# A change to a kernel

A Trainium2 kernel in raw Bass. Each change is traced through the code before it is run; then its result is given, and at the end why.

## The inputs

From the reference program:

~~~python
D_MODEL = 1024
BATCH = 1
SEQ = 512
DEPTH = 1
DEC_BATCH = 1
DEC_SEQ = 64
PAST_LEN = 256
CHUNK = 64
POOL_WIDTH = D_MODEL // 2
POOL_WINDOWS = (2, 4, 8, 16)
N_POOL_GROUPS = len(POOL_WINDOWS)
POOL_GROUP = POOL_WIDTH // N_POOL_GROUPS
POOL_HIST = max(POOL_WINDOWS) - 1
N_HEADS = 4
HEAD_DIM = D_MODEL // (4 * N_HEADS)
V_DIM = 2 * HEAD_DIM
QK_WIDTH = N_HEADS * 2 * HEAD_DIM
ATTN_WIDTH = N_HEADS * V_DIM
PROJ_WIDTH = POOL_WIDTH + 2 * QK_WIDTH + ATTN_WIDTH
MIX_WIDTH = POOL_WIDTH + ATTN_WIDTH
ATTN_SCALE = HEAD_DIM ** -0.5
Q_BLOCK = 128
NEG_INF = -1e30
N_GROUPS = 4
EXPERTS_PER_GROUP = 4
N_EXPERTS = N_GROUPS * EXPERTS_PER_GROUP
TOP_K = 2
D_EXPERT = 256
EPS = 1e-6
kernel_name = "hymba_pool_diffattn_hiermoe_stream_step"
_drawn_inputs = setup_inputs
def setup_inputs(seed: int = 0) -> dict:
    key = jax.random.key(seed)
    ks = jax.random.split(key, 24)
    f32 = jnp.float32
    nrm = lambda k, shape, s: jax.random.normal(k, shape, f32) * s
    return {
        "x_prompt": nrm(ks[0], (BATCH, SEQ, D_MODEL), 1.0),
        "x_sample": nrm(ks[1], (DEC_BATCH, DEC_SEQ, D_MODEL), 1.0),
        "cache_k": nrm(ks[2], (DEPTH, DEC_BATCH, PAST_LEN, N_HEADS, 2 * HEAD_DIM), 1.0),
        "cache_v": nrm(ks[3], (DEPTH, DEC_BATCH, PAST_LEN, N_HEADS, V_DIM), 1.0),
        "state_pool": nrm(ks[4], (DEPTH, DEC_BATCH, POOL_HIST, POOL_WIDTH), 1.0),
        "g_mix": 1.0 + nrm(ks[5], (DEPTH, D_MODEL), 0.05),
        "w_in": nrm(ks[6], (DEPTH, D_MODEL, PROJ_WIDTH), D_MODEL ** -0.5),
        "w_pool": nrm(ks[7], (DEPTH, N_POOL_GROUPS, POOL_GROUP, POOL_GROUP), POOL_GROUP ** -0.5),
        "pool_scale": 1.0 + nrm(ks[8], (DEPTH, POOL_WIDTH), 0.1),
        "lam_q1": nrm(ks[9], (DEPTH, HEAD_DIM), 0.1),
        "lam_k1": nrm(ks[10], (DEPTH, HEAD_DIM), 0.1),
        "lam_q2": nrm(ks[11], (DEPTH, HEAD_DIM), 0.1),
        "lam_k2": nrm(ks[12], (DEPTH, HEAD_DIM), 0.1),
        "g_subln": 1.0 + nrm(ks[13], (DEPTH, V_DIM), 0.05),
        "w_out": nrm(ks[14], (DEPTH, MIX_WIDTH, D_MODEL), MIX_WIDTH ** -0.5),
        "g_ffn": 1.0 + nrm(ks[15], (DEPTH, D_MODEL), 0.05),
        "w_group": nrm(ks[16], (DEPTH, D_MODEL, N_GROUPS), D_MODEL ** -0.5),
        "b_group": nrm(ks[17], (DEPTH, N_GROUPS), 0.01),
        "w_erouter": nrm(ks[18], (DEPTH, D_MODEL, N_EXPERTS), D_MODEL ** -0.5),
        "b_erouter": nrm(ks[19], (DEPTH, N_EXPERTS), 0.01),
        "w_gate": nrm(ks[20], (DEPTH, N_EXPERTS, D_MODEL, D_EXPERT), D_MODEL ** -0.5),
        "w_up": nrm(ks[21], (DEPTH, N_EXPERTS, D_MODEL, D_EXPERT), D_MODEL ** -0.5),
        "w_down": nrm(ks[22], (DEPTH, N_EXPERTS, D_EXPERT, D_MODEL), D_EXPERT ** -0.5),
        "g_final": 1.0 + nrm(ks[23], (D_MODEL,), 0.05),
    }
def setup_inputs(seed=0):
    import zlib
    import numpy as np
    out = dict(_drawn_inputs(seed))
    spreads = {}
    factors = {'lam_q1': 3.596,
     'lam_k1': 7.303,
     'b_group': 12.313,
     'b_erouter': 8.0,
     'lam_q2': 3.439,
     'lam_k2': 8.0}
    for name, (base, spread) in spreads.items():
        noise = np.random.default_rng([zlib.crc32(name.encode()), seed]).standard_normal(out[name].shape)
        drawn = base * np.exp(spread * noise) if base else spread * noise
        out[name] = __import__('jax').numpy.asarray(drawn.astype(out[name].dtype))
    for name, factor in factors.items():
        out[name] = (out[name] * factor).astype(out[name].dtype)
    return out
~~~

## The kernel

This version passes the check below. Parts that the changes do not touch are left out, as marked.

~~~python
import math
from contextlib import ExitStack
import numpy as np
import concourse.bass as bass
from concourse import mybir
F32 = mybir.dt.float32
F32R = mybir.dt.float32r
BF16 = mybir.dt.bfloat16
I32 = mybir.dt.int32
ALU = mybir.AluOpType
ACT = mybir.ActivationFunctionType
X = mybir.AxisListType.X
DS = bass.ds
P = 128
D = 1024
KC = D // P
N_PROMPT, N_SAMPLE = 512, 64
T = N_PROMPT + N_SAMPLE
NT = 5
PT = N_PROMPT // P
# ... lines 21 to 24 left out
H = 4
HD = 64
VD = 2 * HD
# ... lines 28 to 31 left out
EPS = 1e-6
G, EPG = 4, 4
E = G * EPG
FE = 256
FC = FE // P
NL = G + E
# ... lines 38 to 47 stand in the diff
def rows(t):
    return P if t < PT else N_SAMPLE
def build(nc, x_prompt, x_sample, cache_k, cache_v, state_pool, g_mix, w_in, w_pool, pool_scale,
# ... lines 51 to 54 left out
    with ctx:
        def sb(name, shape, dt=F32):
            return ctx.enter_context(nc.sbuf_tensor(name, shape, dt))
        def sb_both(name, shape):
            with nc.sbuf_tensor(name, shape, F32) as plain:
                pass
            return plain, ctx.enter_context(nc.sbuf_tensor(name + "_r", shape, F32R))
        def sem(name):
            return ctx.enter_context(nc.semaphore(name))
# ... lines 64 to 81 left out
        y_dram = nc.dram_tensor("expert_rows", (NSLOT, D), F32, kind="Internal").ap()
# ... lines 83 to 87 left out
        w_out_sb = region_w[:, :].rearrange("p (f n) -> p f n", f=KC)
        w_out_lo = region_w_r[:, :].rearrange("p (f n) -> p f n", f=KC)
# ... lines 90 to 98 left out
        x2 = region_q[:, 0:NT * D].rearrange("p (t d) -> p t d", t=NT)
# ... lines 100 to 122 left out
        otok = region_t[:, 1024:1536]
# ... lines 124 to 134 left out
        yst = region_x[:, 2048:4096].rearrange("p (b d) -> p b d", b=2)
        slot_to_token = region_x[:, D:D + NT * P].rearrange("p (t s) -> p t s", t=NT)
        w_hi_extra = sb("w_hi_extra", [P, D], F32R)
        w_out_hi = [*(region_a_r[:, f * D:(f + 1) * D] for f in range(H)), ring0_r[:, 4096:5120], ring0_r[:, 5120:6144],
                    region_x_r[:, 3072:4096], w_hi_extra[:, :]]
        y1 = [mix[:, t * D:(t + 1) * D] for t in range(PT)] + [region_v[:, 2048:3072]]
        y2 = [region_w[:, 6144:7168], region_w[:, 7168:8192]] + [ring0[:, t * D:(t + 1) * D] for t in range(3)]
        gfin = region_k[:, 0:D]
        ident = sb("ident", [P, P])
        iota_row = sb("iota_row", [P, P])
# ... lines 145 to 161 left out
        rs = sb("rs", [P, 3, NT])
        negm = sb("negm", [P, 2, 2])
        psums = sb("psums", [P, NT, H, 2])
        coef = sb("coef", [P, 2])
        oss = sb("oss", [P, NT, H])
        osc = sb("osc", [P, 4, H])
        rev = sb("rev", [P, 4])
        tokv = sb("tokv", [P, NT, 2], BF16)
        idx = sb("idx", [P, 2], I32)
# ... lines 171 to 178 stand in the diff
        jrow = sb("jrow", [P, MAXOV])
        jbase = sb("jbase", [P, MAXOV])
        ovoff = sb("ovoff", [P, 2 * NT])
        ovw = sb("ovw", [P, 2, NT])
        slot_tok = sb("slot_tok", [P, 1])
        wmain = sb("wmain", [P, 2, NT])
        fix = sb("fix", [P, HIST])
        scratch = [0]
        def rt(*shape):
            n = int(np.prod(shape))
# ... lines 189 to 191 left out
            if len(shape) == 1:
                return a
            names = "abcd"[:len(shape)]
# ... lines 195 to 214 left out
        ps = ctx.enter_context(nc.psum_tensor("ps", [P, 8, 512], F32))
# ... lines 216 to 221 left out
        w_in_loaded = sems("w_in_loaded", 3)
        w_hi_ready = sem("w_hi_ready")
        w_lo_ready = sem("w_lo_ready")
# ... lines 225 to 230 stand in the diff
        xres_loaded = sems("xres_loaded", NT)
        ring_loaded = sems("ring_loaded", RING)
        gfin_loaded = sem("gfin_loaded")
# ... lines 234 to 266 left out
        o_squared = sem("o_squared")
        o_ready = sem("o_ready")
# ... lines 269 to 302 left out
        xg_transposed = sem("xg_transposed")
# ... lines 304 to 309 left out
        down_done = sem("down_done")
        y_evac_act = sem("y_evac_act")
        y_evac_dve = sem("y_evac_dve")
        y_stored = sem("y_stored")
        yst_free = sem("yst_free")
# ... lines 315 to 326 left out
        ov_y_ready = sem("ov_y_ready")
        ov_combine_full = sem("ov_combine_full")
        ov_added = sem("ov_added")
# ... lines 330 to 336 stand in the diff
        out_ready = sem("out_ready")
        out_stored = sem("out_stored")
        wslots_ready = sem("wslots_ready")
        block = ctx.enter_context(nc.Block())
        HALF = T // 2
# ... lines 342 to 345 left out
        def _(sp):
            def load_x(t):
                src = xp[t] if t < PT else xs
                sp.dma_start(xraw[0:rows(t), t % 2, :], src).then_inc(x_loaded[t % 2], 16)
# ... lines 350 to 358 left out
            def load_gate(slot, e, signal=None):
                signal = signal or ring_loaded[slot]
                sp.dma_start(ring[slot][:, 0:WB], wg_v[DS(e, 1)].rearrange("a p n -> (a p) n")).then_inc(signal, 16)
            def load_up(slot, e, signal=None):
                signal = signal or ring_loaded[slot]
                sp.dma_start(ring[slot][:, WB:2 * WB], wu_v[DS(e, 1)].rearrange("a p n -> (a p) n")).then_inc(signal, 16)
            def load_down(slot, e, signal=None):
                signal = signal or ring_loaded[slot]
                sp.dma_start(wd_sb[slot], wd_v[DS(e, 1)].rearrange("a p c n -> (a p) c n")).then_inc(signal, 16)
# ... lines 368 to 392 left out
            def load_w_out(half):
                f = slice(half * H, (half + 1) * H)
                sp.dma_start(w_out_sb[:, f, :], wout_v[:, f, :]).then_inc(w_out_loaded[half], 16)
# ... lines 396 to 408 left out
            for t in range(NT):
                src = xp[t] if t < PT else xs
                sp.dma_start(x2[0:rows(t), t, :], src).then_inc(xres_loaded[t], 16)
# ... lines 412 to 423 left out
            sp.wait_ge(wslots_ready, 1)
            sp.dma_start(gfin, g_final.rearrange("(a d) -> a d", a=1).to_broadcast([P, D])).then_inc(gfin_loaded, 16)
            sp.sem_inc(yst_free, 2)
            def store_rows(i, b, row):
                sp.wait_ge(y_evac_act, i + 2)
                sp.wait_ge(y_evac_dve, i + 2)
                sp.dma_start(y_dram[row, :], yst[:, b, :]).then_inc(y_stored, 16)
            def free_rows(i):
                sp.wait_ge(y_stored, i * 16 + 16)
                sp.sem_inc(yst_free, 1)
            with sp.Fori(0, E // RING - 1) as it:
                for u in range(RING):
                    i = it * RING + u
# ... lines 437 to 443 stand in the diff
            with sp.If(n_ov > 0):
                with sp.Fori(0, MAXOV) as j:
                    with sp.If(j < n_ov):
                        e = sp.value_load(ctl[0:1, DS(j, 1)], min_val=0, max_val=E - 1)
                        load_expert(RING - 1, e, ov_w_loaded)
# ... lines 449 to 456 stand in the diff
        def _(pool):
            made = [0]
            def step(ins):
                made[0] += 1
                ins.then_inc(pool_step, 1)
                pool.wait_ge(pool_step, made[0])
# ... lines 463 to 468 left out
            step(pool.iota(iota_row[:, :], pattern=[[1, P]], base=0, channel_multiplier=0,
# ... lines 470 to 484 left out
            for c in range(KC - V_POOL, KC):
                pool.wait_ge(w_hi_ready, c + 1)
                pool.tensor_tensor(w_in_lo[1][:, c, :], w_in_sb[1][:, c, :], w_in_hi[1][:, c, :].bitcast(F32),
                                   ALU.subtract).then_inc(w_lo_by_pool, 1)
            for t in range(NT):
                pool.wait_ge(v_evac, t + 1)
                dst = vp_v[t] if t < PT else vs_v
                src = v_pr[:, t, :] if t < PT else v_sa[0:N_SAMPLE, 2, :]
                pool.dma_start(dst, src).then_inc(v_stored, 16)
            for t in range(NT):
                pool.wait_ge(ktok_evac, t + 1)
                pool.dma_start(kp_v[t] if t < PT else ks_v, k_st[0:rows(t), t, :]).then_inc(k_stored, 16)
            pool.wait_ge(lam_made, 1)
            pool.partition_broadcast(neglam[:, :], lam_t[0:1, 6:7]).then_inc(lam_spread, 1)
            for g in range(H):
# ... lines 500 to 504 left out
                for lev in range(g + 1):
                    dst = usum[:, lev % 2, :]
                    lo = 2 * shift - 1
                    ins = pool.tensor_tensor(dst[:, lo:EXT], src[:, lo:EXT], src[:, lo - shift:EXT - shift], ALU.add)
                    step(ins)
# ... lines 510 to 515 stand in the diff
            for t in range(NT):
                pool.wait_ge(h2n_ready, t + 1)
                pool.dma_start(h2_dram[t * P:t * P + rows(t), :], h2n[0:rows(t), t % 2, :]).then_inc(h2_stored[t % 2], 16)
# ... lines 519 to 523 left out
            def gather_rows(i):
                pool.wait_ge(idx_ready, i + 1)
                if i >= 2:
                    pool.wait_ge(xg_transposed, i - 1)
                pool.indirect_dma_start(
                    out=xg[:, i % 2, :], out_offset=None, in_=h2_dram,
                    in_offset=bass.IndirectOffsetOnAxis(ap=idx[:, i % 2:i % 2 + 1], axis=0),
# ... lines 531 to 551 stand in the diff
                with pool.Fori(0, MAXOV) as j:
                    with pool.If(j < n_ov):
                        pool.wait_ge(ov_idx_ready, j + 1)
                        pool.sem_inc(ov_gather_begun, 1)
                        pool.indirect_dma_start(
                            out=xg[:, 0, :], out_offset=None, in_=h2_dram,
# ... lines 558 to 563 stand in the diff
        @block.tensor
        def _(pe):
            def transpose_x(t):
                n = rows(t)
# ... lines 568 to 577 left out
            def three_passes(out, lhs_hi, lhs_lo, rhs_hi, rhs_lo, first, last):
# ... lines 579 to 689 left out
            def transpose_o(t):
                m = rows(t)
                pe.wait_ge(o_ready, t + 1)
                for h in range(H):
                    ins = pe.transpose(ps[:, 5 + 2 * (t % 2), h * P:h * P + m], otok[0:m, h * VD:(h + 1) * VD], ident[0:m, 0:m])
                ins.then_inc(oT_full, 1)
            def project_u(n, part):
# ... lines 697 to 700 left out
                for k in range(4 * (n % 2) + 2 * part, 4 * (n % 2) + 2 * part + 2):
# ... lines 702 to 710 left out
            for n in range(UNITS):
                if n + 2 < UNITS:
                    scores(n + 2)
# ... lines 714 to 721 stand in the diff
            pe.wait_ge(exp_done, UNITS)
            pe.wait_ge(aT_evac, UNITS)
            pe.wait_ge(w_pool_loaded, 32)
# ... lines 725 to 734 left out
                    ins = pe.transpose(ps[0:HIST, 6 + b, g * P:(g + 1) * P], ustate[:, b, g, :], ident[:, :])
            ins.then_inc(state_full, 1)
            def project_out(t, half, features):
# ... lines 738 to 744 stand in the diff
                            pe.wait_ge(x2_ready, 2 * (t - 1))
                    if t == 0 and half == 0:
                        pe.wait_ge(pool_evac, 2 if f >= H else H)
# ... lines 748 to 752 left out
                    ins = three_passes(ps[0:n, 2 * (t % 2) + half, :],
                                       mix_hi[:, f, t * P:t * P + n], mix_lo[f][:, t * P:t * P + n],
                                       w_out_hi[f][:, h], w_out_lo[:, f, h], f == H, f == H - 1)
                if features[-1] == H - 1:
                    ins.then_inc(op_full, 1)
            def transpose_h2(t):
                n = rows(t)
# ... lines 760 to 802 left out
            def slot_tokens(b, signal):
                for t in range(NT):
                    ins = pe.matmul(ps[:, 6 + b, 0:2], onehot_all[:, b, t, :], tokv[:, t, :], start=(t == 0), stop=(t == NT - 1))
                ins.then_inc(signal, 1)
            def transpose_rows(b, signal):
# ... lines 808 to 810 left out
                ins.then_inc(signal, 1)
            def gate_up(slot, b, gate_signal, up_signal):
                for w, bank, signal in ((wg_sb[slot], 2, gate_signal), (wu_sb[slot], 3, up_signal)):
# ... lines 814 to 817 left out
                    if signal is not None:
                        ins.then_inc(signal, 1)
            def down(slot, b, signal):
# ... lines 821 to 824 left out
                ins.then_inc(signal, 1)
# ... lines 826 to 831 left out
            def expert(it, u, left):
# ... lines 833 to 840 left out
                pe.wait_ge(ring_loaded[u], it * 48 + 48)
                gate_up(u, b, gate_full, up_full)
                if left is None or left >= 1:
                    pe.wait_ge(xg_loaded[1 - b], it * (8 * RING) + 16 * ((u + 1) // 2 + 1))
# ... lines 845 to 860 left out
            with pe.If(n_ov > 0):
                with pe.Fori(0, MAXOV) as j:
                    with pe.If(j < n_ov):
# ... lines 864 to 873 left out
                        gate_up(RING - 1, 0, None, ov_gate_full)
                        pe.wait_ge(ov_he_ready, j + 1)
                        down(RING - 1, 0, ov_down_done)
                        pe.wait_ge(ov_y_ready, j + 1)
                        for t in range(NT):
                            if t >= 2:
                                pe.wait_ge(ov_added, j * NT + (t - 1))
                            for half in range(2):
                                ins = pe.matmul(ps[0:rows(t), 4 - 2 * (t % 2) + half, :], slot_to_token[:, t, 0:rows(t)],
# ... lines 883 to 888 stand in the diff
                n = rows(t)
                act.wait_ge(x_loaded[t % 2], 16 * (t // 2 + 1))
# ... lines 891 to 894 left out
            def scale_x(t):
                n = rows(t)
                act.wait_ge(x_scale_ready, t + 1)
                act.activation(xn[0:n, t % 2, :], xraw[0:n, t % 2, :], ACT.Copy, scale=rs[0:n, 0, t:t + 1]).then_inc(xn_ready, 1)
            def hT_his(t):
                n = rows(t)
# ... lines 901 to 903 left out
                for k in range(KC):
                    act.activation(hT_hi[:, k, t * P:t * P + n], ps[:, 2 * (t % 2) + k // 4, (k % 4) * P:(k % 4) * P + n],
                                   ACT.Copy, scale=gmix_sb[:, k:k + 1]).then_inc(hT_act, 1)
            def v_out(t):
                n = rows(t)
                act.wait_ge(v_full, t + 1)
                dst = v_pr[:, t, :] if t < PT else v_sa[0:N_SAMPLE, 2, :]
                act.copy(dst, ps[0:n, 4 + t % 2, :]).then_inc(v_evac, 1)
            def w_in_his(j):
                buf = 1 - j % 2
                for c in range(KC if j == 0 else H):
                    part = (slice(None), c, slice(None)) if j == 0 else (slice(None), slice(None), slice(c * P, (c + 1) * P))
# ... lines 916 to 919 left out
                    act.copy(w_in_hi[buf][part], w_in_sb[buf][part]).then_inc(w_hi_ready, 1)
# ... lines 921 to 935 left out
            def head_out(j):
# ... lines 937 to 940 left out
                else:
                    act.activation(qT[:, j - H, 0:HALF], out, ACT.Copy, scale=-SCALE).then_inc(qk_evac_act, 1)
# ... lines 943 to 953 left out
            def w_out_his(c):
# ... lines 955 to 961 left out
                act.copy(w_out_hi[f], w_out_sb[:, f, :]).then_inc(w_out_hi_ready, 1)
# ... lines 963 to 986 left out
            def o_squares(t):
# ... lines 988 to 994 left out
                ins.then_inc(o_squared, 1)
# ... lines 996 to 1023 left out
            for g in range(H):
                act.wait_ge(pool_full, g + 1)
                act.activation(mix_hi[:, g, 0:N_PROMPT], ps[:, g, :], ACT.Copy, scale=pscale[:, g:g + 1]).then_inc(pool_hi_ready, 1)
# ... lines 1027 to 1060 left out
            act.wait_ge(xg_transposed, 1)
# ... lines 1062 to 1065 left out
            def expert(it, u, left):
# ... lines 1067 to 1071 left out
                if left is None or left >= 1:
                    act.wait_ge(xg_transposed, i + 2)
# ... lines 1074 to 1076 left out
                act.wait_ge(down_done, i + 1)
                act.wait_ge(yst_free, i + 1)
                act.copy(yst[:, b, 0:512], ps[:, 4, :]).then_inc(y_evac_act, 1)
            with act.Fori(0, E // RING - 1) as it:
                for u in range(RING):
                    expert(it, u, None)
            for u in range(RING):
                expert(E // RING - 1, u, RING - 1 - u)
            n_ov = act.value_load(ctl[0:1, MAXOV:MAXOV + 1], min_val=0, max_val=MAXOV)
            with act.If(n_ov > 0):
                with act.Fori(0, MAXOV) as j:
                    with act.If(j < n_ov):
                        act.wait_ge(ov_gate_full, j + 1)
                        act.activation(gact[:, 0], ps[:, 2, 0:FE].rearrange("p (c s) -> p c s", c=FC),
                                       ACT.Silu).then_inc(ov_gact_ready, 1)
                    act.nop()
            for t in range(NT):
# ... lines 1094 to 1099 stand in the diff
            def step(ins):
                steps[0] += 1
                ins.then_inc(dve_step, 1)
# ... lines 1103 to 1123 stand in the diff
                step(dve.tensor_scalar(m, ss[0:n, t:t + 1], 1.0 / D, EPS, ALU.mult, ALU.add))
                inverse_root(y, m, tmp, half, signal)
                return y
            def hT_evac(t):
                n = rows(t)
# ... lines 1129 to 1132 left out
                for k in range(KC):
                    if k % 4 == 0:
                        dve.wait_ge(hT_act, KC * t + k + 4)
                    ins = dve.scalar_tensor_tensor(hT_lo[:, k, cols], ps[:, 2 * (t % 2) + k // 4, (k % 4) * P:(k % 4) * P + n],
                                                   gmix_sb[:, k:k + 1], hT_hi[:, k, cols].bitcast(F32), ALU.mult, ALU.subtract)
                ins.then_inc(hT_ready, 1)
            def w_in_los(j, first, last):
                buf = 1 - j % 2
                for c in range(first, last):
                    part = (slice(None), c, slice(None)) if j == 0 else (slice(None), slice(None), slice(c * P, (c + 1) * P))
                    dve.wait_ge(w_hi_ready, c + 1 if j == 0 else KC + (j - 1) * H + c + 1)
                    dve.tensor_tensor(w_in_lo[buf][part], w_in_sb[buf][part], w_in_hi[buf][part].bitcast(F32),
                                      ALU.subtract).then_inc(w_lo_ready, 1)
            def w_out_los(c):
                f = (c + H) % KC
                dve.wait_ge(w_out_hi_ready, c + 1)
                dve.tensor_tensor(w_out_lo[:, f, :], w_out_sb[:, f, :], w_out_hi[f].bitcast(F32),
                                  ALU.subtract).then_inc(w_out_lo_ready, 1)
# ... lines 1151 to 1164 left out
            dve.tensor_reduce(lam_t[:, 0:2], lam_in[:, 0:2, :], X, ALU.add).then_inc(lam_dots, 1)
# ... lines 1166 to 1169 left out
            def head_out(j):
                dve.wait_ge(qk_full, j + 1)
                dst = (kT if j < H else qT)[:, j % H, HALF:T]
# ... lines 1173 to 1185 left out
            dve.tensor_scalar(lam_t[:, 6:7], lam_t[:, 4:5], -LAMBDA_INIT, None, ALU.add).then_inc(lam_made, 1)
# ... lines 1187 to 1189 left out
            def maxima(n):
                t, h = divmod(n, H)
                m, w, b = rows(t), (t + 1) * P if t < PT else PAST + N_SAMPLE, 2 * (n % 2)
# ... lines 1193 to 1198 left out
            def differences(n):
                t, h = divmod(n, H)
                m, w = rows(t), (t + 1) * P if t < PT else PAST + N_SAMPLE
                dve.wait_ge(exp_done, n + 1)
                if n == 0:
                    dve.wait_ge(lam_spread, 1)
                step(dve.reciprocal(coef[0:m, 0:1], psums[0:m, t, h, 1:2]))
                step(dve.scalar_tensor_tensor(coef[0:m, 1:2], psums[0:m, t, h, 0:1], neglam[0:m, :], coef[0:m, 0:1],
# ... lines 1207 to 1225 stand in the diff
                oT = ps[:, 5 + 2 * (t % 2), :].rearrange("p (h q) -> p h q", h=H)[:, :, 0:m]
                dve.wait_ge(oT_full, t + 1)
                if t == 0:
                    dve.wait_ge(k_stored, 16 * NT)
                step(dve.tensor_scalar(mix_hi[:, H:2 * H, cols], oT, gsub[:, 0:1], None, ALU.mult))
                dve.scalar_tensor_tensor(mix_lo_heads[:, :, cols], oT, gsub[:, 0:1], mix_hi[:, H:2 * H, cols].bitcast(F32),
                                         ALU.mult, ALU.subtract).then_inc(oT_evac, 1)
# ... lines 1233 to 1241 left out
            def window_diff(g):
# ... lines 1243 to 1248 left out
                step(dve.tensor_tensor(mixT[:, g, 0:w - 1], fix[:, 0:w - 1], u[:, HIST:HIST + w - 1], ALU.subtract))
                step(dve.scalar_tensor_tensor(mixT[:, g, w - 1:N_PROMPT], s[:, HIST + w - 1:HIST + N_PROMPT], 1.0 / w,
                                              u[:, HIST + w - 1:HIST + N_PROMPT], ALU.mult, ALU.subtract))
                dve.scalar_tensor_tensor(mixT[:, g, N_PROMPT:T], s[:, S0:EXT], 1.0 / w, u[:, S0:EXT],
                                         ALU.mult, ALU.subtract).then_inc(diff_ready, 1)
            maxima(0)
# ... lines 1255 to 1271 stand in the diff
            for g in range(H):
                dve.wait_ge(pool_hi_ready, g + 1)
                dve.scalar_tensor_tensor(mix_lo[g][:, 0:N_PROMPT], ps[:, g, :], pscale[:, g:g + 1], mix_hi[:, g, 0:N_PROMPT].bitcast(F32),
                                         ALU.mult, ALU.subtract).then_inc(pool_evac, 1)
            dve.wait_ge(pool_full, H + 1)
            step(dve.tensor_tensor(mix_hi[:, 0:H, N_PROMPT:T], ps[:, 4, 0:H * N_SAMPLE].rearrange("p (g t) -> p g t", g=H),
                                   wide(pscale[:, :], [P, H, N_SAMPLE]), ALU.mult))
            for g in range(H):
# ... lines 1280 to 1286 stand in the diff
            def residual(t, half):
                n = rows(t)
                c = slice(half * 512, (half + 1) * 512)
                dve.wait_ge(op_full, 2 * t + half + 1)
                dve.wait_ge(xres_loaded[t], 16)
                dve.tensor_tensor(x2[0:n, t, c], ps[0:n, 2 * (t % 2) + half, :], x2[0:n, t, c], ALU.add).then_inc(x2_ready, 1)
            def h2_norm(t):
                n = rows(t)
                dve.wait_ge(x2_squared, 2 * t + 2)
                step(dve.tensor_tensor(ss[0:n, t:t + 1], ss2[0:n, 0, t:t + 1], ss2[0:n, 1, t:t + 1], ALU.add))
                y = row_scale(t)
                dve.tensor_scalar(h2n[0:n, t % 2, :], x2[0:n, t, :], y, None, ALU.mult).then_inc(h2n_ready, 1)
            def h2T_evac(t):
                n = rows(t)
# ... lines 1301 to 1305 left out
            dve.tensor_tensor(wr[:, :, :], wr[:, :, :], wide(gffn_sb[:, :], [P, KC, NL]), ALU.mult).then_inc(wr_scaled, 1)
# ... lines 1307 to 1333 left out
            dve.tensor_tensor(gex, gl, wide(rt1[:, 0, :], T4), ALU.subtract).then_inc(gate_in, 1)
# ... lines 1335 to 1339 left out
            dve.tensor_tensor(rt1[:, 3, :], rt1[:, 1, :], rt1[:, 0, :], ALU.subtract).then_inc(gate_in, 1)
# ... lines 1341 to 1380 left out
            for shift in (1, 2, 4, 8):
                step(dve.tensor_copy(cum[:, 1 - cur, 0:shift], cum[:, cur, 0:shift]))
                step(dve.tensor_tensor(cum[:, 1 - cur, shift:E], cum[:, cur, shift:E], cum[:, cur, 0:E - shift], ALU.add))
                cur = 1 - cur
            incl, start = cum[:, cur, :], cum[:, 1 - cur, :]
            step(dve.tensor_tensor(start, incl, over, ALU.subtract))
            step(dve.tensor_scalar(start, start, float(P), float(E * P - CAP), ALU.mult, ALU.add))
            step(dve.tensor_tensor(start, start, e128[:, :], ALU.subtract))
            dve.wait_ge(h2T_act, NT)
            dve.wait_ge(xg_transposed, 1)
            rows_out(0).then_inc(xT_dve, 1)
            step(dve.tensor_scalar(isov, rank, float(CAP), None, ALU.is_ge))
            over_e = lambda a: a.unsqueeze(1).to_broadcast([P, NT, E])
            step(dve.tensor_tensor(isov, isov, over_e(start), ALU.mult))
            step(dve.tensor_tensor(ylin, rank, isov, ALU.add))
            step(dve.tensor_tensor(ylin, ylin, over_e(e128[:, :]), ALU.add))
            for c in range(2):
                step(dve.tensor_tensor(etmp, m12[:, c], ylin, ALU.mult))
# ... lines 1399 to 1407 stand in the diff
            step(dve.tensor_scalar(ctl[:, 0:MAXOV], jsum[0:1, :], float(E - 1), None, ALU.min))
            dve.tensor_copy(ctl[:, MAXOV:MAXOV + 1], incl[0:1, E - 1:E]).then_inc(routed, 1)
            dve.sem_inc(y_evac_dve, 1)
            def expert(it, u, left):
                i = it * RING + u
                b = u % 2
                if left is None or left >= 2:
                    dve.wait_ge(idx_full, i + 3)
                    dve.wait_ge(xg_loaded[b], it * (8 * RING) + 16 * (u // 2 + 1))
# ... lines 1417 to 1421 left out
                if left is None or left >= 1:
                    dve.wait_ge(xg_transposed, i + 2)
                    rows_out(1 - b).then_inc(xT_dve, 1)
                if left is None or left >= 3:
                    expert_onehot(i + 3, 1 - b).then_inc(onehot_ready, 1)
                dve.wait_ge(down_done, i + 1)
                dve.wait_ge(yst_free, i + 1)
                dve.tensor_copy(yst[:, b, 512:1024], ps[:, 5, :]).then_inc(y_evac_dve, 1)
            with dve.Fori(0, E // RING - 1) as it:
                for u in range(RING):
                    expert(it, u, None)
            for u in range(RING):
                expert(E // RING - 1, u, RING - 1 - u)
            n_ov = dve.value_load(ctl[0:1, MAXOV:MAXOV + 1], min_val=0, max_val=MAXOV)
            dve.wait_ge(idx_full, E)
            dve.wait_ge(onehot_ready, E)
# ... lines 1438 to 1444 stand in the diff
                        def ov_do(ins, n):
                            ins.then_inc(ov_step, 1)
                            dve.wait_ge(ov_step, j * OV_STEPS + n)
                        ov_do(dve.tensor_scalar(ovoff[:, :], yslot_f[:, :, :].rearrange("p c t -> p (c t)"), jbase[:, DS(j, 1)],
                                                None, ALU.subtract), 1)
                        for c in range(2):
                            ins = dve.tensor_tensor(onehot_all[:, c], iota_t, wide(ovoff[:, c * NT:(c + 1) * NT], [P, NT, P]),
                                                    ALU.is_equal)
# ... lines 1453 to 1455 left out
                        offs = ovoff[:, :].rearrange("p (c t) -> p c t", c=2)
                        ov_do(dve.tensor_scalar(ovw[:, :, :], offs, 0.0, None, ALU.is_ge), 2)
                        ov_do(dve.scalar_tensor_tensor(ovw[:, :, :], offs, float(P), ovw[:, :, :], ALU.is_lt, ALU.mult), 3)
                        ov_do(dve.tensor_tensor(ovw[:, :, :], ovw[:, :, :], wtok[:, :, :], ALU.mult), 4)
                        ov_do(dve.tensor_tensor(ovw[:, 0, :], ovw[:, 0, :], ovw[:, 1, :], ALU.add), 5)
                        ov_do(dve.tensor_scalar(slot_tok[:, :], ps[:, 6, 0:1], ps[:, 6, 1:2], float(NOWHERE), ALU.add, ALU.add), 6)
                        for t in range(NT):
                            ins = dve.tensor_scalar(slot_to_token[:, t, :], iota_row[:, :], float(t * P), slot_tok[:, 0:1],
                                                    ALU.add, ALU.is_equal)
                        ov_do(ins, OV_STEPS)
                        dve.wait_ge(ov_transposed, j + 1)
                        dve.tensor_tensor(xT[:, 0], ps[:, 0:2, :].rearrange("p b (k s) -> p (b k) s", k=4),
                                          wide(gffn_sb[:, :], [P, KC, P]), ALU.mult).then_inc(ov_xT_ready, 1)
# ... lines 1469 to 1472 left out
                        dve.tensor_copy(yst[:, 0, :].rearrange("p (b d) -> p b d", b=2), ps[:, 4:6, :]).then_inc(ov_y_ready, 1)
                        for t in range(NT):
                            n, b = rows(t), 4 - 2 * (t % 2)
                            dve.wait_ge(ov_combine_full, j * NT + (t + 1))
                            xt = x2[0:n, t, :].rearrange("p (b d) -> p b d", b=2)
                            dve.scalar_tensor_tensor(xt, ps[0:n, b:b + 2, :], ovw[0:n, 0, t:t + 1], xt,
                                                     ALU.mult, ALU.add).then_inc(ov_added, 1)
# ... lines 1480 to 1507 stand in the diff
        "b_erouter", "w_gate", "w_up", "w_down", "g_final"]
_OUTS = [("y_prompt", (1, N_PROMPT, D)), ("y_sample", (1, N_SAMPLE, D)),
         ("k_prompt", (1, 1, N_PROMPT, H, 2 * HD)), ("v_prompt", (1, 1, N_PROMPT, H, VD)),
         ("pool_prompt", (1, 1, HIST, PW)),
         ("k_sample", (1, 1, N_SAMPLE, H, 2 * HD)), ("v_sample", (1, 1, N_SAMPLE, H, VD)),
# ... lines 1513 to 1523 left out
    for name, shape in _OUTS:
# ... lines 1525 to 1528 left out
~~~

## The check

Each version is built for the chip and then run in the instruction-level simulator with its race detector on. The run must end, and the outputs must be finite and agree with the reference within bounds. A version can fail by a data race, a semaphore race, a deadlock, NaN or inf, wrong values, a read of memory that it has not written, or a refusal by the build. The simulator fills memory that was never written with NaN and refuses most reads of bytes that still belong to an earlier tile.

## Change 1, to the kernel above

~~~diff
--- before.py
+++ after.py
@@ -38,10 +38,11 @@
 CAP = 128
 MAXOV = (2 * T) // (CAP + 1)
 OVK = -(-(T - CAP) // P)
-NSLOT = E * P
+NSLOT = (E - 1) * P
 RING = 4
+SCALED_BY_ACT = (1, 3)
+POOL_TILES = (3, 4)
 NOWHERE = 1024
-EARLY = E - RING + 1
 UNITS = NT * H
 OV_STEPS = 7
 WB = KC * FE
@@ -171,8 +172,7 @@
         ctl = sb("ctl", [1, MAXOV + 1], I32)
         wtok = sb("wtok", [P, 2, NT])
         yslot = sb("yslot", [P, 2, NT], I32)
-        yslot_late = sb("yslot_late", [P, 2, NT], I32)
-        late_f = sb("late_f", [P, 2, NT])
+        w_last = sb("w_last", [P, 2, NT])
         yslot_f = sb("yslot_f", [P, 2, NT])
         rm = sb("rm", [P, NT, E])
         e128 = sb("e128", [P, E])
@@ -225,6 +225,7 @@
         w_lo_by_pool = sem("w_lo_by_pool")
         w_out_hi_ready = sem("w_out_hi_ready")
         w_out_lo_ready = sem("w_out_lo_ready")
+        w_out_lo_by_pool = sem("w_out_lo_by_pool")
         cache_loaded = sem("cache_loaded")
         w_pool_loaded = sem("w_pool_loaded")
         w_out_loaded = sems("w_out_loaded", 2)
@@ -330,7 +331,12 @@
         ov_tile_done = sem("ov_tile_done")
         ov_w_free = sem("ov_w_free")
         ov_gather_begun = sem("ov_gather_begun")
-        early_gathered = sem("early_gathered")
+        last_onehot = sem("last_onehot")
+        rms_ready = sem("rms_ready")
+        scaled = sem("scaled")
+        out_by_pool = sem("out_by_pool")
+        last_full = sem("last_full")
+        combined_by_pool = sem("combined_by_pool")
         y_gathered = sems("y_gathered", NT)
         acc_ready = sem("acc_ready")
         acc_squared = sem("acc_squared")
@@ -437,7 +443,7 @@
                     store_rows(i, u % 2, DS(i * P, P))
                     load_expert(u, i + RING)
                     free_rows(i)
-            for i in range(E - RING, E):
+            for i in range(E - RING, E - 1):
                 store_rows(i, i % 2, slice(i * P, (i + 1) * P))
                 free_rows(i)
             n_ov = sp.value_load(ctl[0:1, MAXOV:MAXOV + 1], min_val=0, max_val=MAXOV)
@@ -449,8 +455,11 @@
                         sp.wait_ge(ov_down_done, j + 1)
                         sp.sem_inc(ov_w_free, 1)
                     sp.nop()
-            for t in range(NT):
-                sp.wait_ge(out_ready, t + 1)
+            for t in (0, 2, 1, 4, 3):
+                if t in SCALED_BY_ACT:
+                    sp.wait_ge(out_by_pool, SCALED_BY_ACT.index(t) + 1)
+                else:
+                    sp.wait_ge(out_ready, t // 2 + 1)
                 sp.dma_start(yp_v[t] if t < PT else ys_v, y2[t][0:rows(t), :]).then_inc(out_stored, 16)
             sp.wait_ge(out_stored, 16 * NT)
         @block.gpsimd
@@ -510,6 +519,10 @@
                     src, shift = dst, 2 * shift
                 pool.tensor_copy(ustate[:, 0, g, :], uext[:, g % 2, N_PROMPT:N_PROMPT + HIST])
                 pool.tensor_copy(ustate[:, 1, g, :], uext[:, g % 2, EXT - HIST:EXT]).then_inc(u_summed, 1)
+                for c in ((), (0,), (1, 2), (3,))[g]:
+                    pool.wait_ge(w_out_hi_ready, c + 1)
+                    pool.tensor_tensor(w_out_lo[:, H + c, :], w_out_sb[:, H + c, :], w_out_hi[H + c].bitcast(F32),
+                                       ALU.subtract).then_inc(w_out_lo_by_pool, 1)
             pool.wait_ge(state_evac, 1)
             pool.dma_start(pool_prompt.rearrange("a b s c -> (a b s) c"), state_out[:, 0, :]).then_inc(state_stored, 16)
             pool.dma_start(pool_sample.rearrange("a b s c -> (a b s) c"), state_out[:, 1, :]).then_inc(state_stored, 16)
@@ -531,21 +544,15 @@
                     bounds_check=T - 1, oob_is_err=False).then_inc(xg_loaded[i % 2], 16)
             for i in range(E):
                 gather_rows(i)
-            def gather_back(t, slots, last_row, signal):
+            pool.wait_ge(wslots_ready, 1)
+            pool.wait_ge(y_stored, 16 * (E - 1))
+            for t in range(NT):
                 n = rows(t)
                 for c, dst in ((0, y1), (1, y2)):
                     pool.indirect_dma_start(
-                        out=dst[t][0:n, :], out_offset=None, in_=y_dram[0:last_row + 1, :],
-                        in_offset=bass.IndirectOffsetOnAxis(ap=slots[0:n, c, t:t + 1], axis=0),
-                        bounds_check=last_row, oob_is_err=False).then_inc(signal, 16)
-            pool.wait_ge(wslots_ready, 1)
-            pool.wait_ge(y_stored, 16 * EARLY)
-            for t in range(NT):
-                gather_back(t, yslot, EARLY * P - 1, early_gathered)
-            pool.wait_ge(early_gathered, 32 * NT)
-            pool.wait_ge(y_stored, 16 * E)
-            for t in range(NT):
-                gather_back(t, yslot_late, NSLOT - 1, y_gathered[t])
+                        out=dst[t][0:n, :], out_offset=None, in_=y_dram,
+                        in_offset=bass.IndirectOffsetOnAxis(ap=yslot[0:n, c, t:t + 1], axis=0),
+                        bounds_check=NSLOT - 1, oob_is_err=False).then_inc(y_gathered[t], 16)
             pool.wait_ge(xg_transposed, E)
             n_ov = pool.value_load(ctl[0:1, MAXOV:MAXOV + 1], min_val=0, max_val=MAXOV)
             with pool.If(n_ov > 0):
@@ -558,6 +565,19 @@
                             in_offset=bass.IndirectOffsetOnAxis(ap=idx[:, 0:1], axis=0),
                             bounds_check=T - 1, oob_is_err=False).then_inc(ov_gathered, 16)
                     pool.nop()
+            pool.wait_ge(last_onehot, 1)
+            for t in POOL_TILES:
+                n = rows(t)
+                pool.wait_ge(y_gathered[t], 32)
+                step(pool.scalar_tensor_tensor(y1[t][0:n, :], y1[t][0:n, :], wmain[0:n, 0, t:t + 1], x2[0:n, t, :],
+                                               ALU.mult, ALU.add))
+                pool.scalar_tensor_tensor(y1[t][0:n, :], y2[t][0:n, :], wmain[0:n, 1, t:t + 1], y1[t][0:n, :],
+                                          ALU.mult, ALU.add).then_inc(combined_by_pool, 1)
+            pool.wait_ge(gfin_loaded, 16)
+            for j, t in enumerate(SCALED_BY_ACT):
+                n = rows(t)
+                pool.wait_ge(scaled, j + 1)
+                pool.tensor_tensor(y2[t][0:n, :], y2[t][0:n, :], gfin[0:n, :], ALU.mult).then_inc(out_by_pool, 1)
             pool.wait_ge(v_stored, 16 * NT)
             pool.wait_ge(k_stored, 16 * NT)
             pool.wait_ge(state_stored, 32)
@@ -714,8 +734,8 @@
                 project_u(n, 0)
                 if n >= 1:
                     weighted_values(n - 1)
-                if n >= 6 and (n - 6) % H == 0:
-                    transpose_o((n - 6) // H)
+                if n >= 7 and n % H == H - 1:
+                    transpose_o(n // H - 1)
                 transpose_a(n)
                 project_u(n, 1)
             weighted_values(UNITS - 1)
@@ -738,7 +758,7 @@
                 n = rows(t)
                 for f in features:
                     if t == 0 and half == 0:
-                        pe.wait_ge(w_out_lo_ready, f - H + 1 if f >= H else f + H + 1)
+                        pe.wait_ge(*((w_out_lo_by_pool, f - H + 1) if f >= H else (w_out_lo_ready, f + 1)))
                     if f == H and half == 0:
                         pe.wait_ge(oT_evac, t + 1)
                         if t >= 2:
@@ -883,6 +903,14 @@
                                                 yst[:, 0, half * 512:(half + 1) * 512], start=True, stop=True)
                             ins.then_inc(ov_combine_full, 1)
                     pe.nop()
+            pe.wait_ge(last_onehot, 1)
+            for t in range(NT):
+                if t >= 2:
+                    pe.wait_ge(acc_ready, t - 1)
+                for half in range(2):
+                    ins = pe.matmul(ps[0:rows(t), 4 - 2 * (t % 2) + half, :], slot_to_token[:, t, 0:rows(t)],
+                                    yst[:, (E - 1) % 2, half * 512:(half + 1) * 512], start=True, stop=True)
+                ins.then_inc(last_full, 1)
         @block.scalar
         def _(act):
             def square_x(t):
@@ -1094,6 +1122,11 @@
                 n = rows(t)
                 act.wait_ge(acc_ready, t + 1)
                 act.activation(y2[t][0:n, :], y1[t][0:n, :], ACT.Square, accum_out=ss[0:n, t:t + 1]).then_inc(acc_squared, 1)
+            act.wait_ge(rms_ready, 1)
+            act.wait_ge(acc_squared, NT)
+            for t in SCALED_BY_ACT:
+                n = rows(t)
+                act.activation(y2[t][0:n, :], y1[t][0:n, :], ACT.Copy, scale=rs[0:n, 0, t:t + 1]).then_inc(scaled, 1)
         @block.vector
         def _(dve):
             steps = [0]
@@ -1103,21 +1136,26 @@
                 dve.wait_ge(dve_step, steps[0])
             def wide(a, shape):
                 return a.unsqueeze(len(a.shape)).to_broadcast(shape)
-            def inverse_root(y, m, tmp, half, signal=None):
+            def root_guess(y, m, tmp, half):
                 dve.tensor_scalar(half, m, -0.5, None, ALU.mult)
                 step(dve.tensor_scalar(tmp.bitcast(I32), m.bitcast(I32), 1, None, ALU.arith_shift_right))
                 step(dve.tensor_scalar(y.bitcast(I32), tmp.bitcast(I32), -1.0, float(0x5F3759DF), ALU.mult, ALU.add))
-                for it in range(3):
-                    if half.shape[-1] == 1:
-                        step(dve.scalar_tensor_tensor(tmp, y, half, y, ALU.mult, ALU.mult))
-                    else:
-                        step(dve.tensor_tensor(tmp, y, y, ALU.mult))
-                        step(dve.tensor_tensor(tmp, tmp, half, ALU.mult))
-                    last = dve.scalar_tensor_tensor(y, tmp, 1.5, y, ALU.add, ALU.mult)
-                    if it == 2 and signal is not None:
-                        last.then_inc(signal, 1)
-                    else:
-                        step(last)
+            def root_step(y, tmp, half, signal=None):
+                if half.shape[-1] == 1:
+                    step(dve.scalar_tensor_tensor(tmp, y, half, y, ALU.mult, ALU.mult))
+                else:
+                    step(dve.tensor_tensor(tmp, y, y, ALU.mult))
+                    step(dve.tensor_tensor(tmp, tmp, half, ALU.mult))
+                last = dve.scalar_tensor_tensor(y, tmp, 1.5, y, ALU.add, ALU.mult)
+                if signal is None:
+                    step(last)
+                else:
+                    last.then_inc(signal, 1)
+            def inverse_root(y, m, tmp, half, signal=None):
+                root_guess(y, m, tmp, half)
+                root_step(y, tmp, half)
+                root_step(y, tmp, half)
+                root_step(y, tmp, half, signal)
             def row_scale(t, signal=None):
                 n = rows(t)
                 m, y, tmp, half = (rs[0:n, 1, t:t + 1], rs[0:n, 0, t:t + 1], rs[0:n, 2, t:t + 1], ovoff[0:n, t:t + 1])
@@ -1207,19 +1245,26 @@
                                               ALU.mult, ALU.mult))
                 dve.scalar_tensor_tensor(prob[0:m, n % 2, 0, 0:w], prob[0:m, n % 2, 1, 0:w], coef[0:m, 1:2],
                                          prob[0:m, n % 2, 0, 0:w], ALU.mult, ALU.add).then_inc(a_ready, 1)
-            def o_norm(t):
+            def o_norm(t, part):
                 m = rows(t)
                 r0, q, fac = osc[0:m, 0, :], osc[0:m, 1, :], osc[0:m, 2, :]
-                step(dve.reciprocal(r0, psums[0:m, t, :, 0]))
-                step(dve.tensor_tensor(q, r0, r0, ALU.mult))
-                dve.wait_ge(o_squared, t + 1)
-                step(dve.tensor_tensor(q, q, oss[0:m, t, :], ALU.mult))
-                step(dve.tensor_scalar(q, q, 1.0 / VD, EPS, ALU.mult, ALU.add))
-                inverse_root(fac, q, osc[0:m, 3, :], ovoff[0:m, NT:NT + H])
-                step(dve.tensor_tensor(fac, fac, r0, ALU.mult))
-                dve.tensor_tensor(otok[0:m, :].rearrange("p (h v) -> p h v", h=H),
-                                  ps[0:m, 5 + 2 * (t % 2), :].rearrange("p (h v) -> p h v", h=H),
-                                  wide(fac, [m, H, VD]), ALU.mult).then_inc(o_ready, 1)
+                tmp, half = osc[0:m, 3, :], ovoff[0:m, NT:NT + H]
+                if part == 0:
+                    step(dve.reciprocal(r0, psums[0:m, t, :, 0]))
+                    step(dve.tensor_tensor(q, r0, r0, ALU.mult))
+                    dve.wait_ge(o_squared, t + 1)
+                    step(dve.tensor_tensor(q, q, oss[0:m, t, :], ALU.mult))
+                    step(dve.tensor_scalar(q, q, 1.0 / VD, EPS, ALU.mult, ALU.add))
+                    root_guess(fac, q, tmp, half)
+                elif part == 1:
+                    root_step(fac, tmp, half)
+                    root_step(fac, tmp, half)
+                else:
+                    root_step(fac, tmp, half)
+                    step(dve.tensor_tensor(fac, fac, r0, ALU.mult))
+                    dve.tensor_tensor(otok[0:m, :].rearrange("p (h v) -> p h v", h=H),
+                                      ps[0:m, 5 + 2 * (t % 2), :].rearrange("p (h v) -> p h v", h=H),
+                                      wide(fac, [m, H, VD]), ALU.mult).then_inc(o_ready, 1)
             def oT_out(t):
                 m = rows(t)
                 cols = slice(t * P, t * P + m)
@@ -1255,17 +1300,16 @@
             for n in range(UNITS):
                 if n + 1 < UNITS:
                     maxima(n + 1)
-                if n >= 7 and (n - 7) % H == 0:
-                    oT_out((n - 7) // H)
+                if n >= 8 and n % H == 0:
+                    oT_out(n // H - 2)
                 if n % H == 2 and n < 4 * H:
                     u_history(n // H)
                 differences(n)
-                if n % H == 1 and n >= H:
-                    o_norm(n // H - 1)
+                if n % H >= 1 and n >= H:
+                    o_norm(n // H - 1, n % H - 1)
                 if n % H == 0 and n >= 8:
                     window_diff((n - 8) // H)
-                if 2 * H <= n < 4 * H and n % 2 == 0:
-                    w_out_los((n - 2 * H) // 2)
+            oT_out(NT - 2)
             window_diff(H - 1)
             for c in range(H, 2 * H):
                 w_out_los(c)
@@ -1280,7 +1324,8 @@
                 ins = dve.scalar_tensor_tensor(mix_lo[g][:, N_PROMPT:T], ps[:, 4, g * N_SAMPLE:(g + 1) * N_SAMPLE],
                                                pscale[:, g:g + 1], mix_hi[:, g, N_PROMPT:T].bitcast(F32), ALU.mult, ALU.subtract)
             ins.then_inc(pool_evac_sample, 1)
-            o_norm(NT - 1)
+            for part in range(3):
+                o_norm(NT - 1, part)
             dve.wait_ge(state_full, 1)
             dve.tensor_copy(state_out[:, :, :], ps[0:HIST, 6:8, :]).then_inc(state_evac, 1)
             oT_out(NT - 1)
@@ -1399,9 +1444,10 @@
                 step(dve.tensor_reduce(yslot_f[:, c, :], etmp, X, ALU.add))
             step(dve.scalar_tensor_tensor(wmain[:, :, :], yslot_f[:, :, :], float(NSLOT), wtok[:, :, :], ALU.is_lt, ALU.mult))
             step(dve.tensor_scalar(yslot[:, :, :], yslot_f[:, :, :], float(NSLOT - 1), None, ALU.min))
-            step(dve.tensor_scalar(late_f[:, :, :], yslot_f[:, :, :], float(EARLY * P), float(NSLOT), ALU.is_lt, ALU.mult))
-            step(dve.scalar_tensor_tensor(late_f[:, :, :], yslot_f[:, :, :], float(NSLOT - 1), late_f[:, :, :], ALU.min, ALU.add))
-            dve.tensor_copy(yslot_late[:, :, :], late_f[:, :, :]).then_inc(wslots_ready, 1)
+            step(dve.tensor_scalar(w_last[:, :, :], yslot_f[:, :, :], float(NSLOT), None, ALU.is_ge))
+            step(dve.scalar_tensor_tensor(w_last[:, :, :], yslot_f[:, :, :], float(E * P), w_last[:, :, :], ALU.is_lt, ALU.mult))
+            step(dve.tensor_tensor(w_last[:, :, :], w_last[:, :, :], wtok[:, :, :], ALU.mult))
+            dve.tensor_tensor(w_last[:, 0, :], w_last[:, 0, :], w_last[:, 1, :], ALU.add).then_inc(wslots_ready, 1)
             step(dve.tensor_tensor(jcmp, incl.unsqueeze(1).to_broadcast([P, MAXOV, E]), wide(jrow[:, :], [P, MAXOV, E]),
                                    ALU.is_le))
             step(dve.tensor_reduce(jsum, jcmp, X, ALU.add))
@@ -1438,7 +1484,7 @@
             dve.wait_ge(xg_loaded[0], 8 * E)
             dve.wait_ge(xg_loaded[1], 8 * E)
             dve.wait_ge(xT_act, E)
-            dve.wait_ge(yst_free, E + 2)
+            dve.wait_ge(yst_free, E + 1)
             with dve.If(n_ov > 0):
                 with dve.Fori(0, MAXOV) as j:
                     with dve.If(j < n_ov):
@@ -1480,28 +1526,47 @@
                         dve.wait_ge(ov_added, (j + 1) * NT)
                         dve.sem_inc(ov_tile_done, 1)
                     dve.nop()
+            dve.wait_ge(xg_transposed, E)
+            dve.wait_ge(wslots_ready, 1)
+            step(dve.tensor_scalar(slot_tok[:, :], ps[:, 7, 0:1], ps[:, 7, 1:2], float(NOWHERE), ALU.add, ALU.add))
+            for t in range(NT):
+                ins = dve.tensor_scalar(slot_to_token[:, t, :], iota_row[:, :], float(t * P), slot_tok[:, 0:1],
+                                        ALU.add, ALU.is_equal)
+            ins.then_inc(last_onehot, 1)
             def combine(t):
                 n = rows(t)
-                dve.wait_ge(early_gathered, 32 * NT)
                 dve.wait_ge(y_gathered[t], 32)
                 step(dve.scalar_tensor_tensor(y1[t][0:n, :], y1[t][0:n, :], wmain[0:n, 0, t:t + 1], x2[0:n, t, :],
                                               ALU.mult, ALU.add))
-                dve.scalar_tensor_tensor(y1[t][0:n, :], y2[t][0:n, :], wmain[0:n, 1, t:t + 1], y1[t][0:n, :],
+                step(dve.scalar_tensor_tensor(y1[t][0:n, :], y2[t][0:n, :], wmain[0:n, 1, t:t + 1], y1[t][0:n, :],
+                                              ALU.mult, ALU.add))
+            def add_last(t):
+                n, b = rows(t), 4 - 2 * (t % 2)
+                dve.wait_ge(last_full, t + 1)
+                if t in POOL_TILES:
+                    dve.wait_ge(combined_by_pool, POOL_TILES.index(t) + 1)
+                acc = y1[t][0:n, :].rearrange("p (b d) -> p b d", b=2)
+                dve.scalar_tensor_tensor(acc, ps[0:n, b:b + 2, :], w_last[0:n, 0, t:t + 1], acc,
                                          ALU.mult, ALU.add).then_inc(acc_ready, 1)
             def finish(tiles):
                 c = slice(tiles[0], tiles[-1] + 1)
                 dve.wait_ge(acc_squared, tiles[-1] + 1)
                 m, y, tmp, half = rs[:, 1, c], rs[:, 0, c], rs[:, 2, c], ovoff[:, c]
                 step(dve.tensor_scalar(m, ss[:, c], 1.0 / D, EPS, ALU.mult, ALU.add))
-                inverse_root(y, m, tmp, half)
+                inverse_root(y, m, tmp, half, rms_ready)
+                dve.wait_ge(rms_ready, 1)
                 for t in tiles:
+                    if t in SCALED_BY_ACT:
+                        continue
                     n = rows(t)
                     dve.scalar_tensor_tensor(y2[t][0:n, :], y1[t][0:n, :], rs[0:n, 0, t:t + 1], gfin[0:n, :],
                                              ALU.mult, ALU.mult).then_inc(out_ready, 1)
             dve.wait_ge(gfin_loaded, 16)
             step(dve.memset(ss[N_SAMPLE:P, NT - 1:NT], 1.0))
             for t in range(NT):
-                combine(t)
+                if t not in POOL_TILES:
+                    combine(t)
+                add_last(t)
             finish(range(NT))
 _INS = ["x_prompt", "x_sample", "cache_k", "cache_v", "state_pool", "g_mix", "w_in", "w_pool", "pool_scale",
         "lam_q1", "lam_k1", "lam_q2", "lam_k2", "g_subln", "w_out", "g_ffn", "w_group", "b_group", "w_erouter",
~~~

### Trace

1. The hunks, in order.
- Constants: `NSLOT` drops from 2048 to 1920, `EARLY` goes, and two tile lists arrive.
- Buffers: `yslot_late` and `late_f` go; `w_last` [P,2,5] fp32 arrives.
- Semaphores: `w_out_lo_by_pool`, `last_onehot`, `rms_ready`, `scaled`, `out_by_pool`, `last_full` and `combined_by_pool` are added; `early_gathered` goes.
- SP: expert 15 is no longer stored, and output stores run in order 0,2,1,4,3.
- Pool: it makes four `w_out_lo` blocks, does one gather pass, combines tiles 3 and 4, and multiplies tiles 1 and 3 by `gfin`.
- PE: `transpose_o` is one unit later, `project_out` waits are split, and final matmuls read `yst[:, 1]` into banks 4,5 / 2,3.
- ACT: it scales tiles 1 and 3.
- DVE: the root is split, `o_norm` has three parts, `oT_out` is later, `w_last` is made, the wait becomes `yst_free` E+1, and there is a last one-hot from bank 7 plus `add_last`.

2. Do the attention moves deadlock? `o_norm(0, part)` runs at n = 5, 6, 7. PE reaches `transpose_o(0)` at n = 7 and waits for `o_ready` 1. Before that signal DVE needs `maxima(8)` and `differences(7)`. Their scores came from `scores(n + 2)` at PE n = 6 and n = 5, so they are already issued. `oT_out(0)` runs at DVE n = 8 after `maxima(9)`, whose scores open PE n = 7. A middle trip: n = 11 gives part 2 of t = 1, `transpose_o(1)`, then `oT_out(1)` at 12. Last: n = 19 gives t = 3, then `oT_out(NT - 2)` after the loop. Every tile appears once and no cycle shows.

3. Is scratch shared across the parts damaged? `osc` and `ovoff[:, 5:9]` hold values from n = 5 to 7. `differences` uses `coef`, and `row_scale` uses columns 0 to 4 of `ovoff`. `otok` is rewritten at n = 11, after `oT_out(0)` waited for `oT_full` 1. For tile 4, `oT_out(3)` precedes. This holds.

4. Does the later `oT_out(3)` collide in bank 7 with the state transposes `ps[0:HIST, 6 + b, ...]`? Formerly `differences(19)` followed it, so `aT_evac` 20 covered it. Now `window_diff(3)`, with `diff_ready` 4, follows it. The pool matmuls between consume the differences, but PE's waits there are left out, so this cannot be settled from the printed code. It is plausibly covered by `diff_ready`.

5. The Pool's `w_out_lo`: g = 1 waits for `w_out_hi_ready` 1, g = 2 for 2 and 3, g = 3 for 4. Could this starve `window_diff`? Formerly DVE needed counts 1 to 4 at n = 8, 10, 12, 14 and ran through, so ACT produces them without DVE passing those units. `window_diff(2)` at n = 16 needs only count 1 before `u_summed` 3. DVE now makes c = 4..7, f = 0..3, raising `w_out_lo_ready` to 1..4. PE waits for `f + 1` there, and for `f - H + 1` on the Pool's semaphore. The counts agree. `w_out_lo` shares the bytes of `w_out_sb`, but each block is overwritten only after its high half is taken.

6. Slots: expert 15 owns 1920..2047. `wmain` is zero from 1920, and `yslot` is clamped to 1919, a row of expert 14, which is stored. `w_last` is `(slot >= 1920)`, then `(slot < 2048) * that`, times `wtok`, summed over two choices. Overflow slots start from `float(E * P - CAP)` plus rank 128 = 2048, so they are excluded. `jbase` is built in lines left out.

7. Gather: the Pool waits for `y_stored` 240 = 16·15 and `wslots_ready`. The old first pass wrote the same destinations after 13 stores, so they are free. `y_gathered[t]` reaches 32, and both combiners wait for it.

8. `yst_free`: SP gives 2, then one per store 0..14, total 17 = E + 1. DVE's last expert needs 16. No deadlock.

9. What did the dropped store carry? `store_rows(15)` waited for `y_evac_act` 17 and `y_evac_dve` 17, and `free_rows(15)` produced `yst_free` 18. DVE's `yst_free, E + 2` therefore covered ACT's copy for expert 15. Now `yst_free` 17 comes from `store_rows(14)`, which waits only for `y_evac_act` 16, satisfied by ACT's copy for expert 14.

10. Follow expert 15. ACT does `act.copy(yst[:, b, 0:512], ps[:, 4, :]).then_inc(y_evac_act, 1)` with b = 1, after `down_done` 16 and `yst_free` 16. DVE copies bank 5 to `yst[:, 1, 512:1024]` itself. DVE then waits for `idx_full`, `onehot_ready`, `xg_loaded`, `xT_act` E, `yst_free` 17, `xg_transposed` E and `wslots_ready`. `xT_act` counts row transposes, whose last is made in ACT's expert 14 (`xg_transposed, i + 2`). None follows ACT's last copy.

11. PE then does `pe.wait_ge(last_onehot, 1)` and for t = 0 a matmul into bank 4 that reads `yst[:, 1, 0:512]`. Is ACT's copy ordered before it? `last_onehot` follows only DVE's work. With n_ov = 0 the overflow chain through `ov_gact_ready` is absent. ACT's next printed signals are `acc_squared`, which follow `acc_ready`, which itself follows this matmul. So no printed path leads from ACT's copy to PE. If no left-out line orders them, the matmul can read the half-written `yst`, and it writes bank 4 while ACT reads bank 4. The Trainium skill's PSUM page names two engines on one bank and quadrant at once a collision.

12. Could a left-out PE line close it? Lines 845 to 860 hold the tail of `expert`, the loops and the `n_ov` load, among others. `down(15)` needs bank 4 free from expert 14, count 16, not 17. A wait for 17 was not needed formerly: in overflow, `down` follows `ov_he_ready`, behind DVE's wait for 18. Such a line is possible but nothing printed points to it.

13. Does n_ov = 0 hold? 1152 assignments over 16 experts average 72 against 128 slots, and the raised biases have spread near 0.1, so overflow is unlikely.

14. Bank 7 as token source: expert 15 has b = 1, so `slot_tokens` wrote `ps[:, 7, 0:2]`, and DVE waited for `idx_full` 16. Overflow uses bank 6 and `yst[:, 0]`. Sound. Banks 2,3 at t = 1 were read before `down_done` 16. For t = 2, `acc_ready` 1 covers `add_last(0)`.

15. The tail: the Pool's second operation waits through `step`, and `combined_by_pool` 1, 2 precede `add_last(3)`, `add_last(4)`. ACT waits for `rms_ready` and `acc_squared` 5 before overwriting `y2`. The Pool waits for `scaled`. SP waits for `out_ready` 1, 2, 3 for tiles 0, 2, 4 and `out_by_pool` 1, 2 for tiles 1, 3. The Pool operands are all in SBUF. These close.

16. The leading finding is a possible lost ordering of ACT's last evacuation: `yst[:, 1, 0:512]` and bank 4 are reached by PE with no printed wait behind `y_evac_act` 17. The values would probably be right in time, since DVE's one-hot work delays PE, but a race detector judges ordering. Step 4 is a lesser possible race. The forecast is a data race, with the left-out PE lines as the remaining doubt.

Verdict before the run: it fails with a data race (chance of passing: 23 in 100).

### Result

The version was refused by the build.

~~~text
ValueError: I-568: Engine Pool is invalid for TensorScalarPtr instruction. Must be DVE. A scalar_tensor_tensor runs only on the Vector engine (DVE), and the compiler refuses the program. Use nc.vector.scalar_tensor_tensor
  line 1591, in kernel: build(nc, **args)
  line 465, in build: @block.gpsimd
  line 572, in _: step(pool.scalar_tensor_tensor(y1[t][0:n, :], y1[t][0:n, :], wmain[0:n, 0, t:t + 1], x2[0:n, t, :],
~~~

## Trying a fix

The build refuses `step(pool.scalar_tensor_tensor(y1[t][0:n, :], y1[t][0:n, :], wmain[0:n, 0, t:t + 1], x2[0:n, t, :],` at line 572: I-568 says that a `TensorScalarPtr` instruction is invalid on engine Pool and that `scalar_tensor_tensor` runs only on DVE. The change set this off by moving the combine of tiles 3 and 4 into the `POOL_TILES` loop; the next operation there has the same form. A repair that keeps this whole combine on the Pool has to give `y1*w0 + x2 + y2*w1` in operations the Pool takes. `tensor_tensor`, which it already runs, can read each weight as a broadcast, so the Pool keeps the tiles. Steps 9 to 11 suspected a second fault, hidden by the refusal: PE reads `yst[:, 1, 0:512]` and writes bank 4 with no printed wait for `y_evac_act` 17. Unless a left-out line already holds it, a wait for `E + 1` on PE restores what the dropped store carried.

~~~diff
--- before.py
+++ after.py
@@ -570,8 +570,10 @@
                 n = rows(t)
                 pool.wait_ge(y_gathered[t], 32)
-                step(pool.scalar_tensor_tensor(y1[t][0:n, :], y1[t][0:n, :], wmain[0:n, 0, t:t + 1], x2[0:n, t, :],
-                                               ALU.mult, ALU.add))
-                pool.scalar_tensor_tensor(y1[t][0:n, :], y2[t][0:n, :], wmain[0:n, 1, t:t + 1], y1[t][0:n, :],
-                                          ALU.mult, ALU.add).then_inc(combined_by_pool, 1)
+                for c, dst in ((0, y1), (1, y2)):
+                    step(pool.tensor_tensor(dst[t][0:n, :], dst[t][0:n, :],
+                                            wmain[0:n, c, t:t + 1].to_broadcast([n, D]), ALU.mult))
+                step(pool.tensor_tensor(y1[t][0:n, :], y1[t][0:n, :], x2[0:n, t, :], ALU.add))
+                pool.tensor_tensor(y1[t][0:n, :], y1[t][0:n, :], y2[t][0:n, :],
+                                   ALU.add).then_inc(combined_by_pool, 1)
             pool.wait_ge(gfin_loaded, 16)
             for j, t in enumerate(SCALED_BY_ACT):
@@ -905,4 +907,5 @@
                     pe.nop()
             pe.wait_ge(last_onehot, 1)
+            pe.wait_ge(y_evac_act, E + 1)
             for t in range(NT):
                 if t >= 2:
~~~

Only `tensor_tensor` is left in the Pool's combine, and `step` orders each of its three intermediate results before the next operation, so `combined_by_pool` still reaches 1 and 2. The new PE wait can be met: the old last store waited for the same 17, and ACT's last copy needs nothing from the final matmuls. No buffer is added. Risks are the broadcast operand's acceptance on the Pool and the left-out waits around bank 7 from step 4. Passing is more likely than not. Chance of passing: 79 in 100.

The patched version passed the check.

The run confirms that the build takes `tensor_tensor` with a broadcast weight on the Pool; the patched version was not run on a chip. The refusal is cured and the Pool keeps both tiles. The PE wait, resting on left-out lines, was never tested alone. "restores what the dropped store carried" is only partly true: SP can still refill ring slot 3 on overflow while expert 15 reads it, unless the left-out body of `load_expert` waits for that. `sp.wait_ge(down_done, E)` belongs before the overflow load. The pass says nothing of this if, as step 13 expects, the checked inputs do not overflow.

## Why change 1 failed

The rule comes from the build's message: a `scalar_tensor_tensor` belongs to the Vector engine only. Before the change, the printed lines that combined all the tiles stood on the DVE queue, and that kept them legal. Shapes, values and waits play no part. The race forecast in step 16 was not what stopped this version, and no run shows it.

On a chip. The build refuses this version, so no program exists and nothing reaches a chip.

The trace in hindsight. Step 15 went wrong. It passed the Pool combine with "The Pool operands are all in SBUF. These close", so it tested memory and semaphores but assumed that the opcode was allowed on that engine. In the printed kernel before the change every `scalar_tensor_tensor` is issued by `dve`, while the Pool's two-input arithmetic is plain `pool.tensor_tensor`. That called for a separate check.

Step 9 asked what the dropped store carried and followed only `yst_free`. It missed that SP's wait for `y_evac_act` 17 also stood before the overflow load into ring slot 3.

Steps 9 to 11 and 16 forecast a race on `yst[:, 1, 0:512]` and bank 4. The failing version was never simulated, and the patched version ran with the PE wait already added, so its pass does not settle the question. Step 12 had left the missing PE lines open; "no printed path" did not support a forecast as firm as the one made.

To carry over. When a change moves arithmetic to another engine, check each new instruction kind against that engine before tracing its waits; here a `scalar_tensor_tensor` with a per-partition scalar was legal on DVE and refused on Pool. When a store is removed, list every later instruction on its queue that its waits stood in front of, and every wait on another engine that its signals satisfied.
